# A change to a kernel

A Trainium2 kernel in Tile. Each change is traced through the code before it is run; then its result is given, and at the end why.

## The inputs

From the reference program:

~~~python
D_MODEL = 1024
BATCH = 1
SEQ = 1024
DEPTH = 1
CHUNK = 64
N_LEFT_CHUNKS = 8
BAND = (N_LEFT_CHUNKS + 1) * CHUNK
ATT_HEADS = 8
ATT_HEAD_DIM = 64
D_ATT = ATT_HEADS * ATT_HEAD_DIM
D_CONV = D_MODEL // 2
CONV_WIDTH = 3
MAX_REL = 128
N_REL = 2 * MAX_REL + 1
EPS = 1e-6
NEG_BIG = -1e30
IN_SIZES = (D_ATT, D_ATT, D_ATT, D_ATT, D_CONV, D_CONV, D_CONV, D_CONV, D_MODEL, D_MODEL)
IN_COLS = sum(IN_SIZES)
IN_SPLITS = tuple(int(s) for s in np.cumsum(IN_SIZES)[:-1])
N_MEM = 256
HEAD_DIM = 64
A_HEADS = 8
A_WIDTH = A_HEADS * HEAD_DIM
IDX_HEADS = 4
IDX_DIM = 64
TOPK_MAX = 256
B_HEADS = 4
B_VDIM = 2 * HEAD_DIM
B_WIDTH = B_HEADS * B_VDIM
MIX_WIDTH = A_WIDTH + B_WIDTH
IN_SIZES_2 = (A_WIDTH, HEAD_DIM, HEAD_DIM, IDX_HEADS * IDX_DIM, IDX_DIM, IDX_HEADS,
            2 * B_HEADS * HEAD_DIM, 2 * B_HEADS * HEAD_DIM, B_WIDTH)
IN_COLS_2 = sum(IN_SIZES_2)
X_HEADS = 4
X_HEAD_DIM = D_MODEL // X_HEADS
D_FF = 2816
CONV_W = 3
ROPE_THETA = 10000.0
Q_BLOCK = 128
def setup_inputs(seed=0):
    out = dict(first_inputs(seed))
    for name, value in second_inputs(seed + 1).items():
        if name != "x":
            out[name + "_2"] = value
    return out
def setup_inputs(seed=0):
    import zlib
    import numpy as np
    out = dict(_drawn_inputs(seed))
    spreads = {}
    factors = {'rel_bias': 6.65,
     'conv_b': 5.764,
     'g_mix_2': 2.784,
     'g_qa_2': 8.0,
     'g_ka_2': 8.0,
     'g_qb_2': 5.704,
     'g_kb_2': 5.765,
     'lam_k1_2': 8.0,
     'g_xattn_2': 8.0,
     'g_mem_2': 8.0,
     'g_xq_2': 8.0,
     'g_xk_2': 8.0,
     'g_ffn_2': 4.126,
     'conv_b_2': 5.611}
    for name, (base, spread) in spreads.items():
        noise = np.random.default_rng([zlib.crc32(name.encode()), seed]).standard_normal(out[name].shape)
        drawn = base * np.exp(spread * noise) if base else spread * noise
        out[name] = __import__('jax').numpy.asarray(drawn.astype(out[name].dtype))
    for name, factor in factors.items():
        out[name] = (out[name] * factor).astype(out[name].dtype)
    return out
~~~

## The kernel

This version passes the check below. Parts that the changes do not touch are left out, as marked.

~~~python
import math
from contextlib import ExitStack
from itertools import chain
import concourse.bass as bass
import concourse.tile as tile
from concourse import mybir
F32 = mybir.dt.float32
F32R = mybir.dt.float32r
I32 = mybir.dt.int32
BF16 = mybir.dt.bfloat16
U16 = mybir.dt.uint16
AF = mybir.ActivationFunctionType
OP = mybir.AluOpType
AX = mybir.AxisListType
PSUM = bass.MemoryType.PSUM
DRAM = bass.MemoryType.DRAM
EPS = 1e-6
NEG = -1e30
LOWEST = -1.0e38
BIG = 3.0e38
LAM_INIT = 0.8 - 0.6 * math.exp(-0.3 * 0)
GELU_C = math.sqrt(2.0 / math.pi)
GV = {}
# ... lines 24 to 28 left out
NGV = _o
BV = {}
# ... lines 31 to 34 left out
NBV = _o
def weave(main, fill, rate):
    m = f = 0.0
    alive = True
    for c in main:
        m += c
        while alive and f < rate * m:
            c2 = next(fill, None)
            if c2 is None:
                alive = False
            else:
                f += c2
    return fill
def later(tc, gen, n):
    while True:
        p = tc.cur_priority
        tc.cur_priority = p + n
        c = next(gen, None)
        tc.cur_priority -= n
        if c is None:
            return
        yield c
# ... lines 57 to 69 left out
def drain(*streams):
    for s in streams:
        for _ in s:
            pass
DEPTH = 2
LAG = 7
LAG2 = 7
GATE = 7
TURN = 2
SEL = range(3, 33, 3)
class Kernel:
    BUFS = {"U": 32, "P": 6, "PT": 4, "wr": 1, "wh": 2, "wl": 2, "st": 24, "st2": 2, "S": 2, "T": 2, "A": 1, "D": 1}
    PS = ("S", "T", "A", "D")
    def __init__(self, ctx, tc, I, out, stop=None):
        self.tc, self.nc, self.I, self.out, self.stop = tc, tc.nc, I, out, stop
        self.n = 0
        self.sb = ctx.enter_context(tc.tile_pool(name="sb", bufs=1))
        self.ps = ctx.enter_context(tc.tile_pool(name="ps", bufs=1, space=PSUM))
        self.dr = ctx.enter_context(tc.tile_pool(name="dr", bufs=1, space=DRAM))
        self.ptags = ["P"]
        self.pn = 0
        self.clock = self.hist_next = 0.0
        self.hist = []
    def t(self, tag, shape, dt=F32, name=None):
        self.n += 1
        pool = self.ps if tag in self.PS else self.sb
        return pool.tile(shape, dt, tag=tag, name=f"{name or tag}{self.n}", bufs=self.BUFS[tag])
    def big(self, tag, dt=F32):
        return self.t(tag, [128, 1024], dt)
    def st(self, n=32, dt=F32):
        return self.t("st", [128, 32], dt)[:, :n]
    def const(self, shape, dt=F32, name=None):
        self.n += 1
        return self.sb.tile(shape, dt, tag=f"c{self.n}", name=f"{name}{self.n}", bufs=1)
    def act(self, out, in_, f=AF.Copy, **kw):
        return self.nc.scalar.activation(out, in_, f, **kw)
    def tt(self, out, a, b, op):
        return self.nc.vector.tensor_tensor(out, a, b, op=op)
    def stt(self, out, a, s, b, op0, op1):
        return self.nc.vector.scalar_tensor_tensor(out, a, s, b, op0=op0, op1=op1)
    def ts(self, out, a, s1, s2, op0, op1=None, **kw):
        if op1 is None:
            return self.nc.vector.tensor_scalar(out, a, s1, None, op0=op0, **kw)
        return self.nc.vector.tensor_scalar(out, a, s1, s2, op0=op0, op1=op1, **kw)
    def split(self, hi, lo, src, scale=None):
        if scale is None:
            self.act(hi, src)
            self.tt(lo, src, hi.bitcast(F32), OP.subtract)
        else:
            self.act(hi, src, scale=scale)
            self.stt(lo, src, scale, hi.bitcast(F32), OP.mult, OP.subtract)
    def after(self, ins, gate):
        if gate is not None:
            self.tc.add_manual_dep(ins.ins, gate.ins.name,
                                   mybir.DependencyInfo(mybir.DependencyClass.Sync, mybir.DependencyReason.DATA),
                                   reason="load no earlier than its place")
    def load(self, x, ap, gate=None):
        self.after(self.nc.sync.dma_start(x, ap), gate)
        return x
    def ago(self, ns):
        for t, ins in reversed(self.hist):
            if t <= self.clock - ns:
                return ins
        return self.hist[0][1]
    def dspill(self, src):
        self.n += 1
        dt = self.dr.tile([128, 1024], F32, name=f"sp{self.n}", tag=f"sp{self.n}", bufs=1)
        self.nc.gpsimd.dma_start(dt, src)
        return dt
    pool_lo = False
    pre = {}
    def w(self, ap, tag="wr", gate=None):
        n = ap.shape[-1]
        raw = self.load(self.t(tag, [128, n]), ap, gate)
        hi = self.t("wh", [128, n], F32R)
        lo = self.t("wl", [128, n], F32R)
        self.act(hi, raw)
        if self.pool_lo:
            self.nc.gpsimd.tensor_tensor(lo, raw, hi.bitcast(F32), op=OP.subtract)
        else:
            self.tt(lo, raw, hi.bitcast(F32), OP.subtract)
        return hi, lo
    def mm(self, out, l, r, start, stop):
        self.last = self.nc.tensor.matmul(out, l, r, start=start, stop=stop, skip_group_check=True)
        self.clock += max(60.0, math.prod(r.shape[1:]) / (0.6 if l.dtype == F32 else 2.4))
        if self.clock > self.hist_next:
            self.hist.append((self.clock, self.last))
            self.hist_next = self.clock + 1000.0
        return self.last
    def mm3(self, out, lh, ll, rh, rl, start, stop):
        self.mm(out, lh, rh, start, False)
        self.mm(out, ll, rh, False, False)
        self.mm(out, lh, rl, False, stop)
    def dense(self, ps, w, x, half, wo=0, rot=0):
        wh, wl = w
        sl = slice(half * 512, half * 512 + 512)
        n = len(x)
        for k in range(n):
            kk = (k + rot) % n
            xh, xl = x[kk]
            c = wo + kk * 128
            self.mm3(ps, wh[:, c:c + 128], wl[:, c:c + 128], xh[:, sl], xl[:, sl], k == 0, k == n - 1)
    def dense_full(self, wap, x, w=None, wo=0, rot=0):
        if w is None:
            w = self.w(wap)
        ps = self.t("S", [128, 1024])
        for half in range(2):
            self.dense(ps[:, half * 512:half * 512 + 512], w, x, half, wo=wo, rot=rot)
        return ps
    def rsqrt(self, v, n):
        sh, y, g = self.st(n, I32), self.st(n), self.st(n)
        self.ts(sh, v.bitcast(I32), 1, None, OP.logical_shift_right)
        self.ts(y.bitcast(I32), sh, -1.0, float(0x5F3759DF), OP.mult, OP.add)
        for _ in range(3):
            self.stt(g, y, -0.5, y, OP.mult, OP.mult)
            self.tt(g, g, v, OP.mult)
            self.stt(y, g, 1.5, y, OP.add, OP.mult)
        return y
    def col_sums(self, acc, nt):
        ps = self.t("A", [128, 512])
        for j in range(nt):
            self.mm(ps[:, j:j + 1], acc[:, j * 128:j * 128 + 128], self.ones[:, 0:1], j == 0, j == nt - 1)
        return ps[:, :nt]
    def bcast(self, r, ps, n):
        for j in range(n):
            self.nc.tensor.transpose(ps[:, j * 128:j * 128 + 128], r[:, j:j + 1].to_broadcast([128, 128]), self.ident)
    def mean_rsqrt(self, ps, nt, inv):
        v = self.st(nt)
        self.ts(v, ps, inv, EPS, OP.mult, OP.add)
        return self.rsqrt(v, nt)
    def add_sq(self, acc, x, first, scale=None, pool=False):
        kw = {} if scale is None else {"scale": scale}
        if first:
            self.act(acc, x, AF.Square, **kw)
        else:
            sq = self.big("P")[:, :acc.shape[-1]]
            self.act(sq, x, AF.Square, **kw)
            if pool:
                self.nc.gpsimd.tensor_tensor(acc, acc, sq, op=OP.add)
            else:
                self.tt(acc, acc, sq, OP.add)
    def gv(self, name, k):
        return self.gvec[:, GV[name] + k:GV[name] + k + 1]
    def dump(self, tiles):
        for k, x in enumerate(tiles):
            self.nc.sync.dma_start(self.out[k], x)
        return True
    def dump_hl(self, pairs):
        for k, (hi, lo) in enumerate(pairs):
            x = self.big("P")
            self.tt(x, hi.bitcast(F32), lo.bitcast(F32), OP.add)
            self.nc.sync.dma_start(self.out[k], x)
        return True
    def setup(self):
        nc, I = self.nc, self.I
        self.gvec = self.const([128, NGV], name="gvec")
        nc.scalar.dma_start(self.gvec, I["gv"])
        bv = self.bvec = self.const([128, NBV], name="bvec")
        nc.scalar.dma_start(bv, I["bv"].to_broadcast([128, NBV]))
        self.posi = self.const([128, 8], I32, name="posi")
        nc.scalar.dma_start(self.posi, I["pos"])
        self.ident = self.const([128, 128], name="ident")
        nc.gpsimd.memset(self.ident, 0.0)
        nc.gpsimd.affine_select(self.ident, self.ident, pattern=[[-1, 128]], compare_op=OP.not_equal, fill=1.0,
                                base=0, channel_multiplier=1)
        self.ones = self.const([128, 1], name="ones")
        nc.gpsimd.memset(self.ones, 1.0)
        self.cs = self.const([128, 2, 8, 32], name="cs")
        self.neg = self.const([128, 1], name="neg")
        nc.gpsimd.memset(self.neg, NEG)
        self.junk = {"a": self.const([128, 1024], mybir.dt.int8, name="jka"),
                     "d": self.const([128, 1024], BF16, name="jkd")}
    def rope_base(self):
        pf = self.st(8)
        self.nc.vector.tensor_copy(pf, self.posi)
        v3 = lambda: self.big("PT")[:, :256].rearrange("p (t d) -> p t d", t=8)
        ang = v3()
        for t in range(8):
            self.ts(ang[:, t, :], self.bvec[:, BV["fr"]:BV["fr"] + 32], pf[:, t:t + 1], None, OP.mult)
        tp = 2.0 * math.pi
        c1 = 6.28125
        c2 = float.fromhex("0x1.fb4p-10")
        c3 = tp - c1 - c2
        for s, (q, add) in enumerate(((0.25, math.pi / 2), (0.0, 0.0))):
            kk, rr = v3(), v3()
            self.ts(kk, ang, 1.0 / tp, q, OP.mult, OP.add)
            self.ts(kk, kk, 12582912.0, 12582912.0, OP.add, OP.subtract)
            self.stt(rr, kk, -c1, ang, OP.mult, OP.add)
            self.stt(rr, kk, -c2, rr, OP.mult, OP.add)
            self.stt(rr, kk, -c3, rr, OP.mult, OP.add)
            if add:
                self.ts(rr, rr, add, None, OP.add)
            self.ts(rr, rr, 3.1415925, -3.1415925, OP.min, OP.max)
            self.act(self.cs[:, s], rr, AF.Sin)
# ... lines 264 to 287 left out
    def mem_kv(self, d):
# ... lines 289 to 303 left out
        for h in range(4):
# ... lines 305 to 326 left out
            T = self.t("T", [128, 512])
# ... lines 328 to 365 left out
    def scores(self, S, w, q, khs, koff):
        n = 1 if w <= 512 else 2
        c = w // n
        v = S.rearrange("p (n x) -> p n x", n=2)[:, :n, :c]
        for b in range(n):
            for z, k in enumerate(khs):
                self.mm(v[:, b, :], q, k[:, koff + b * c:koff + b * c + c], z == 0, z == len(khs) - 1)
        return v, n, c
    def put_q(self, Q, src, cols, scale=None):
        for a in range(2):
            o, p = slice(64 * a, 64 * a + 64), slice(64 - 64 * a, 128 - 64 * a)
            if scale is None:
                self.act(Q[a][o, cols], src[o])
                self.tt(Q[a][p, cols], src[o], Q[a][o, cols].bitcast(F32), OP.subtract)
            else:
                self.act(Q[a][o, cols], src[o], scale=scale)
                self.stt(Q[a][p, cols], src[o], scale, Q[a][o, cols].bitcast(F32), OP.mult, OP.subtract)
    def move_q(self, Q, src, cols, scale=None):
        n = cols.stop - cols.start
        hi, dma = Q[0][:, cols], self.nc.sync.dma_start
        lo = self.big("PT")[:, :n].bitcast(F32R)
        self.split(hi, lo, src, scale)
        f = lambda x: x.bitcast(F32)
        dma(f(Q[1][0:64, cols]), f(hi[64:]))
        dma(f(Q[1][64:128, cols]), f(lo[64:]))
        dma(f(hi[64:]), f(lo[:64]))
    def put_k(self, K, src, cols):
        self.split(K[0][0][:, cols], K[0][1][:, cols], src)
        f = lambda x: x.bitcast(F32)
        for z in range(2):
            x, y = K[0][z][:, cols], K[1][z][:, cols]
            self.nc.sync.dma_start(f(y[0:64]), f(x[64:]))
            self.nc.sync.dma_start(f(y[64:]), f(x[64:]))
            self.nc.sync.dma_start(f(x[64:]), f(x[:64]))
    def soft(self, v, n, c, add, scale=None):
        tag = self.ptags[self.pn % len(self.ptags)]
        self.pn += 1
        P = self.big(tag)
# ... lines 404 to 413 left out
    def transposed(self, bl):
        T = self.t("T", [128, 512])
        for j, b in enumerate(bl):
            self.nc.tensor.transpose(T[:, j * 128:j * 128 + 128], b, self.ident)
        n = len(bl) * 128
        PT = self.t("PT", [128, 2, 512], F32R)
        self.split(PT[:, 0, :n], PT[:, 1, :n], T[:, :n])
        return PT
    def put_R(self, r):
        for half in range(2):
            ps = self.t("T", [128, 512])
            self.bcast(r[:, half * 4:half * 4 + 4], ps, 4)
            self.act(self.R[:, half * 512:half * 512 + 512], ps)
# ... lines 427 to 448 left out
    def v_heads(self, g, hn, small=False):
        V = [self.t("U", [128, 2, 4, 2, 64], F32R) for _ in range(4)]
        for t0, nt, ps in self.tok_group(lambda kh: self.I["wv1"][g, kh], hn, 256, small=small, inner=small):
            for t in range(t0, t0 + nt):
                d = V[t // 2][:, t % 2]
                self.split(d[:, :, 0], d[:, :, 1], ps[:, t - t0].rearrange("p (h d) -> p h d", h=4), scale=self.rx[:, t:t + 1])
        return V
    def times_R(self, ps, sl, tag="PT"):
        x = self.big(tag)[:, sl.start - sl.start:sl.stop - sl.start]
        self.tt(x, ps, self.R[:, sl], OP.mult)
        return x
    def qk_proj(self, pr, hn, res):
        Q = [self.big("U", F32R) for _ in range(2)]
        w = self.w(self.I["w1"][pr])
        for half in range(2):
            sl = slice(half * 512, half * 512 + 512)
            ps = self.t("D", [128, 512])
            self.dense(ps, w, hn, half)
            self.put_q(Q, self.times_R(ps, sl), sl, scale=0.125)
            yield 5200
        K = [[self.big("U", F32R) for _ in range(2)] for _ in range(2)]
        w = self.w(self.I["w1"][4 + pr])
        for half in range(2):
            sl = slice(half * 512, half * 512 + 512)
            ps = self.t("D", [128, 512])
            self.dense(ps, w, hn, half)
            self.put_k(K, self.times_R(ps, sl), sl)
            yield 5200
        res[pr] = (Q, K)
    def qk_start(self, w, hn, res):
        Q = [self.big("U", F32R) for _ in range(2)]
        K = [[self.big("U", F32R) for _ in range(2)] for _ in range(2)]
        ps = [self.t("S", [128, 1024]) for _ in range(2)]
        for k in range(8):
            xh, xl = hn[k]
            for z in range(2):
                wh, wl = [x[:, k * 128:k * 128 + 128] for x in w[z]]
                for half in range(2):
                    sl = slice(half * 512, half * 512 + 512)
                    self.mm3(ps[z][:, sl], wh, wl, xh[:, sl], xl[:, sl], k == 0, k == 7)
        for half in range(2):
            sl = slice(half * 512, half * 512 + 512)
            self.put_q(Q, self.times_R(ps[0][:, sl], sl), sl, scale=0.125)
            self.put_k(K, self.times_R(ps[1][:, sl], sl), sl)
        res[0] = (Q, K)
    def z_gate(self, p, hn, att, attg):
        w = self.w(self.I["w1"][8 + p])
        hi, lo = self.big("U", F32R), self.big("U", F32R)
        for half in range(2):
            sl = slice(half * 512, half * 512 + 512)
            z = self.t("D", [128, 512])
            self.dense(z, w, hn, half)
            z = self.times_R(z, sl, "P")
            th = self.big("P")[:, :512]
            self.act(th, z, AF.Tanh, scale=0.5)
            self.stt(th, th, 1.0, z, OP.add, OP.mult)
            self.tt(th, th, att[p][:, sl], OP.mult)
            self.split(hi[:, sl], lo[:, sl], th, scale=0.5)
            yield 5200
        attg[p] = [self.dspill(x.bitcast(F32)) for x in (hi, lo)]
    def band_scores(self, h, g, Q, K, bias):
        Ps, rs, j0s = [], self.st(), []
        for u in range(2):
            i = 2 * g + u
            j0 = max(0, i - 4)
            w = (i - j0 + 1) * 128
            S = self.t("S", [128, 1024])
            v, n, c = self.scores(S, w, Q[:, i * 128:i * 128 + 128], K, j0 * 128)
            P, r1 = self.soft(v, n, c, bias[:, 640 - w:])
            self.nc.vector.reciprocal(rs[:, u:u + 1], r1)
            Ps.append(P)
            j0s.append(j0)
        return Ps, rs, j0s
    def band_out(self, h, g, V, at, Ps, rs, j0s):
        a = h % 2
        o, p = slice(64 * a, 64 * a + 64), slice(64 - 64 * a, 128 - 64 * a)
        i0 = 2 * g
        order = []
        if j0s[1] > j0s[0]:
            order.append((j0s[0], 0))
        order.append((i0 + 1, 1))
        for j in range(j0s[1], i0 + 1):
            order += [(j, 0), (j, 1)]
        blocks = [Ps[u][:, (j - j0s[u]) * 128:(j - j0s[u]) * 128 + 128] for j, u in order]
        O = self.t("A", [128, 512])
        first = True
        for b0 in range(0, len(blocks), 4):
            PT = self.transposed(blocks[b0:b0 + 4])
            od = order[b0:b0 + 4]
            b = 0
            while b < len(od):
                j, u = od[b]
                wide = 2 if b + 1 < len(od) and od[b + 1][0] == j else 1
                for s in range(2):
                    self.mm(O[:, u * 128:u * 128 + wide * 128], V[0][j // 2][:, j % 2, V[1]].rearrange("p s d -> p (s d)"),
                            PT[:, s, b * 128:b * 128 + wide * 128], first, False)
                    first = False
                b += wide
            yield 870
        self.bcast(rs, O[:, 256:512], 2)
        c2 = self.t("st2", [128, 256])
        self.act(c2[o], O[p, :256])
        self.tt(c2[o], O[o, :256], c2[o], OP.add)
        self.tt(at[o, i0 * 128:i0 * 128 + 256], c2[o], O[o, 256:512], OP.mult)
        yield 200
    def band_pair(self, pr, QK, V, at):
        Q, K = QK
        todo = [(a, g) for a in range(2) for g in range(4)]
        bias, prev = {}, None
        def get_bias(a):
            h = 2 * pr + a
            b = self.big("P")[:, :640]
            self.load(b, self.I["biasT"][h], self.ago(3000))
            self.nc.gpsimd.memset(b[0:64, 576:640], NEG)
            self.nc.gpsimd.memset(b[64:128, 0:64], NEG)
            bias[a] = b
        get_bias(0)
        for a, g in todo + [(None, None)]:
            cur = None
            if a is not None:
                cur = (a, g) + self.band_scores(2 * pr + a, g, Q[a], K[a], bias[a])
                if g == 1 and a == 0:
                    get_bias(1)
                yield 1000
            if prev is not None:
                pa, pg, Ps, rs, j0s = prev
                yield from self.band_out(2 * pr + pa, pg, (V, 2 * (pr % 2) + pa), at, Ps, rs, j0s)
            prev = cur
    def block1(self):
        I = self.I
        self.gate = None
        self.R = self.const([128, 1024], name="R")
        w = [self.w(I["w1"][0])]
        hn = self.x_load(lambda: w.append(self.w(I["w1"][4], tag="P")))
        if self.stop == "hn":
            return self.dump_hl(hn)
        att, attg, qk = {}, {}, {}
        self.qk_start(w, hn, qk)
        self.pre = {kh: self.w(I["wv1"][0, kh], gate=self.gate0) for kh in range(2)}
        V = {0: self.v_heads(0, hn, small=True)}
        V1 = [self.dspill(x.rearrange("p a b c d -> p (a b c d)").bitcast(F32)) for x in self.v_heads(1, hn)]
        def fill(p):
            if p:
                yield from self.z_gate(p - 1, hn, att, attg)
            if p < 3:
                yield from self.qk_proj(p + 1, hn, qk)
        for p in range(4):
            if p == 2:
                V[1] = [self.t("U", [128, 2, 4, 2, 64], F32R) for _ in range(4)]
                for x, d in zip(V[1], V1):
                    self.load(x.rearrange("p a b c d -> p (a b c d)").bitcast(F32), d, self.ago(3000))
            att[p] = self.big("U")
            self.after(self.nc.gpsimd.memset(att[p][:, 0:8], 0.0), self.ago(0))
            drain(weave(self.band_pair(p, qk.pop(p), V[p // 2], att[p]), fill(p), 1.2))
        drain(self.z_gate(3, hn, att, attg))
        if self.stop == "att":
            return self.dump([att[p] for p in range(4)])
        for p in range(4):
            hl = [self.big("U", F32R) for _ in range(2)]
            for x, d in zip(hl, attg[p]):
                self.load(x.bitcast(F32), d, self.ago(4000))
            attg[p] = hl
        attg = [attg[p] for p in range(4)]
        if self.stop == "attg":
            return self.dump_hl(attg)
        self.rope_base()
        mt = [self.big("U" if d < 6 else "P") for d in range(8)]
        whole = slice(0, 1024)
        def gates(c0, wname, src, first):
            wy = None
            for d in range(8):
                g = self.dense_full(I["w1"][c0 + d], hn)
                th = self.times_R(g, whole, "P")
                self.act(th, th, AF.Tanh, scale=0.5)
                if d % 2 == 0:
                    wy = self.w(I[wname][d // 2])
                y = self.dense_full(None, src, w=wy, wo=(d % 2) * 512)
                if first:
                    self.stt(mt[d], th, 1.0, y, OP.add, OP.mult)
                else:
                    self.stt(th, th, 1.0, y, OP.add, OP.mult)
                    self.tt(mt[d], mt[d], th, OP.add)
        gates(28, "wao", attg, True)
        convg = []
        R2 = self.big("PT")
        self.act(R2, self.R, AF.Square)
        for d in range(4):
            gc = self.dense_full(I["w1"][16 + d], hn)
            u1 = self.big("PT")
            self.act(u1, gc)
            u = self.dense_full(I["w1"][20 + d], hn)
            self.tt(u1, u, u1, OP.mult)
            self.tt(u1, u1, R2, OP.mult)
            t0 = self.big("P")
            cw = lambda j: self.gvec[:, GV["cw1"] + 4 * j + d:GV["cw1"] + 4 * j + d + 1]
            self.act(t0, u1, AF.Identity, scale=cw(2), bias=self.gv("cb1", d))
            self.stt(t0[:, 1:], u1[:, :1023], cw(1), t0[:, 1:], OP.mult, OP.add)
            self.stt(t0[:, 2:], u1[:, :1022], cw(0), t0[:, 2:], OP.mult, OP.add)
            gb = self.dense_full(I["w1"][12 + d], hn)
            self.tt(t0, t0, gb, OP.mult)
            self.nc.gpsimd.tensor_tensor(t0, t0, self.R, op=OP.mult)
            z = self.times_R(self.dense_full(I["w1"][24 + d], hn), whole)
            th = self.big("P")
            self.act(th, z, AF.Tanh, scale=0.5)
            self.stt(th, th, 1.0, z, OP.add, OP.mult)
            self.tt(t0, t0, th, OP.mult)
            hi, lo = self.big("U", F32R), self.big("U", F32R)
            self.split(hi, lo, t0, scale=0.5)
            convg.append((hi, lo))
        if self.stop == "convg":
            return self.dump_hl(convg)
        gates(36, "wco", convg, False)
        if self.stop == "m":
            return self.dump(mt)
        ms = []
        for d in range(8):
            tag = "PT" if d < 2 else "U"
            hi, lo = self.big(tag, F32R), self.big(tag, F32R)
            self.split(hi, lo, mt[d], scale=0.5)
            ms.append((hi, lo))
        acc1, acc2 = self.big("P"), self.big("P")
        fgm = self.const([128, 8], name="fgm")
        self.tt(fgm, self.gvec[:, GV["final"]:GV["final"] + 8], self.gvec[:, GV["mix"]:GV["mix"] + 8], OP.mult)
        self.x1, self.hn2 = [], []
        for d in range(8):
            x = self.load(self.big("P"), I["xT"][d], self.ago(8000))
            ps = self.dense_full(I["wo1"][d], ms)
            self.tt(x, x, ps, OP.add)
            hi, lo = self.big("U", F32R), self.big("U", F32R)
            self.split(hi, lo, x, scale=fgm[:, d:d + 1])
            self.hn2.append((hi, lo))
            self.add_sq(acc1, x, d == 0)
            self.add_sq(acc2, x, d == 0, scale=self.gv("final", d))
            self.x1.append(self.dspill(x))
        if self.stop == "x1":
            return self.dump(self.x1)
        self.acc12 = acc1, acc2
    def rms1(self):
        v = self.v12 = self.st(24)
        self.ts(v[:, :8], self.col_sums(self.acc12[0], 8), 1.0 / 1024, EPS, OP.mult, OP.add)
        self.nc.vector.reciprocal(v[:, 16:24], v[:, :8])
    def rms2(self):
        v = self.v12
        self.r1 = self.const([128, 8], name="r1")
        self.r12 = self.const([128, 8], name="r12")
        self.stt(v[:, 8:16], self.col_sums(self.acc12[1], 8), 1.0 / 1024, v[:, 16:24], OP.mult, OP.mult)
        self.ts(v[:, 8:16], v[:, 8:16], EPS, None, OP.add)
        r = self.rsqrt(v[:, :16], 16)
        self.nc.vector.tensor_copy(self.r1, r[:, :8])
        self.tt(self.r12, r[:, :8], r[:, 8:], OP.mult)
    def rope_tab(self, g):
        t = self.t("PT", [128, 2, 8, 64])
        for half in range(2):
# ... lines 702 to 712 left out
    def rope(self, ps, t0, nt, nh, tab, outs, norm=False, rq=None):
# ... lines 714 to 729 left out
        A = tab[:, 0, t0:t0 + nt][:, :, None, :].to_broadcast([128, nt, nh, 64])
        self.tt(a, raw, A, OP.mult)
        for z in range(2):
            d, e = slice(32 * z, 32 * z + 32), slice(32 - 32 * z, 64 - 32 * z)
            B = tab[:, 1, t0:t0 + nt, d][:, :, None, :].to_broadcast([128, nt, nh, 32])
# ... lines 735 to 743 left out
    def v_split(self, ps, t0, nt, dst):
        for t in range(nt):
            self.split(dst[:, t, 0], dst[:, t, 1], ps[:, t], scale=self.r12[:, t0 + t:t0 + t + 1])
    def mixer(self):
        nc, I = self.nc, self.I
# ... lines 749 to 762 left out
        KI = [self.big("U", F32R) for _ in range(2)]
        KA = [self.big("U", F32R) for _ in range(2)]
        VA = self.big("U", F32R)
        for t0, nt, ps in self.tok_group(lambda kh: I["w2b"][kh], hn2, 196, then=lambda kh: I["w2i"][kh], mid={(0, 7): self.rms1, (1, 1): self.rms2}):
# ... lines 767 to 769 left out
            for K, c, tab, nm in ((KI, 0, tab_i, False), (KA, 64, tab_k, True)):
                ko = self.big("P")[:, :256].rearrange("p (t h d) -> p t h d", t=4, h=1)
                self.rope(ps[:, :, c:c + 64], t0, nt, 1, tab, [(ko, slice(0, 1))], norm=nm)
                T = self.t("T", [128, 512])
# ... lines 774 to 780 left out
        QI = [self.big("U", F32R) for _ in range(4)]
        groups = [lambda kh, n=n, g=g: I[n][g, kh] for n in ("w2q", "w2k", "w2v", "w2a") for g in range(2)]
        for t0, nt, ps in self.tok_group(lambda kh: I["w2i"][kh], hn2, 256, then=groups[0]):
            qo = self.big("P")
            self.rope(ps, t0, nt, 4, tab_i, [(qo.rearrange("p (t h d) -> p t h d", t=4, h=4), slice(0, 4))])
            for pr in range(2):
                T = self.t("T", [128, 512])
# ... lines 788 to 799 left out
        def index():
            for i in range(7, 1, -1):
                w = (i + 1) * 128
                sc = self.SC[i]
                for h in range(4):
                    S = self.t("S", [128, 1024])
# ... lines 806 to 822 left out
        def some(n):
            for _ in range(n):
                if steps:
                    self.topk_step(steps.pop(0))
        rqb = [self.const([128, 8, 8], name="rqb") for _ in range(2)]
        rqa = [self.const([128, 8, 8], name="rqa") for _ in range(2)]
        QB, KB, QA, VB = {}, {}, {}, {}
# ... lines 830 to 862 left out
        def mask(i):
            if not um:
                um.append((self.t("U", [128, 2048], BF16), [0]))
            u, c = um[-1]
            w = (i + 1) * 128
            if c[0] + w > 2048:
                um.append((self.t("U", [128, 2048], BF16), [0]))
                u, c = um[-1]
            self.M[i] = u[:, c[0]:c[0] + w]
            c[0] += w
# ... lines 873 to 879 left out
        def select():
            while steps:
                some(1)
                yield 1
            for _ in fin:
                yield 1
# ... lines 886 to 893 left out
        OB = []
# ... lines 895 to 907 left out
        KA, VA = [], self.big("U", F32R)
# ... lines 909 to 912 left out
        OA = []
# ... lines 914 to 952 left out
    ACT_TILES = (5, 6, 7)
    def topk_init(self):
        nc = self.nc
        C = self.const([128, 6], I32, name="C")
# ... lines 957 to 964 left out
        F = self.st(6, I32)
# ... lines 966 to 972 left out
    def counts(self, SD):
        C, cnt, lim = self.tk
        for i in range(2, 8):
            w, j = (i + 1) * 128, i - 2
            if i in self.ACT_TILES:
                self.act(self.junk["a"][:, :w], self.SC[i], AF.Sign, scale=-1.0, bias=C[:, j:j + 1].bitcast(F32),
                         accum_out=cnt[:, j:j + 1])
            else:
                self.nc.vector.tensor_scalar(self.junk["d"][:, :w], SD[i], C[:, j:j + 1].bitcast(F32), None,
                                             op0=OP.is_lt, op1=OP.add, accum_out=cnt[:, j:j + 1])
    def topk_step(self, b):
        C, cnt, lim = self.tk
        self.counts(self.SH if b >= 16 else self.SC)
        acc, g = self.st(6, I32), self.st(6)
        self.tt(g, cnt, lim, OP.is_gt)
        self.ts(acc, g, float(1 << b), float(1 << b >> 1), OP.mult, OP.add)
        self.tt(C, C, acc, OP.bitwise_xor)
    def topk_final(self):
        nc = self.nc
        C = self.tk[0]
# ... lines 993 to 1018 left out
    def diff_prep(self, h, qd, kd):
        Q = [self.big("U", F32R) for _ in range(2)]
        K = [[self.big("U", F32R) for _ in range(2)] for _ in range(2)]
        for src, isq in ((qd, True), (kd, False)):
            x = self.load(self.big("U"), src, self.ago(6000))
            for half in range(2):
                T = self.t("T", [128, 512])
# ... lines 1026 to 1034 left out
    def diff_scores(self, h, i, Q, K, rqb):
# ... lines 1036 to 1038 left out
        for m in range(2):
            S = self.t("S", [128, 1024])
# ... lines 1041 to 1050 left out
    def diff_out(self, h, i, e1, st, VB, Y, ss):
        O = self.t("A", [128, 512])
        last = None
        for j0 in list(range(0, i + 1, 4)) + [None]:
            cur = None
            if j0 is not None:
                js = range(j0, min(j0 + 4, i + 1))
                T = self.t("T", [128, 512])
# ... lines 1059 to 1061 left out
                PT = self.big("PT")
# ... lines 1063 to 1077 left out
    def diff_end(self, Y, ss):
        self.ts(ss, ss, 1.0 / 128, EPS, OP.mult, OP.add)
        r = self.rsqrt(ss, 8)
        self.ts(r, r, 1.0 - LAM_INIT, None, OP.mult)
        Y3 = Y.rearrange("p (t d) -> p t d", t=8)
        self.tt(Y3, Y3, r[:, :, None].to_broadcast([128, 8, 128]), OP.mult)
        return Y3
    def diff_turn(self, Y3, OB):
        hi, lo = self.big("U", F32R), self.big("U", F32R)
        for half in range(2):
            T = self.t("T", [128, 512])
            for t in range(4):
                self.nc.tensor.transpose(T[:, t * 128:t * 128 + 128], Y3[:, half * 4 + t], self.ident)
            cols = slice(half * 512, half * 512 + 512)
            self.split(hi[:, cols], lo[:, cols], T)
        OB.append((hi, lo))
    def diff(self, qk0, QB, KB, VB, rqb, OB, sel):
        from collections import deque
        qk, vb, heads, ahead, turn = {0: qk0}, {0: VB[0]}, {}, deque(), None
        n = 0
        for h, i in [(h, i) for h in range(4) for i in range(8)] + [(None, None)] * DEPTH:
            if h is not None:
                if i == 0:
                    heads[h] = (self.big("U"), self.st(8))
                ahead.append((h, i) + self.diff_scores(h, i, *qk[h], rqb))
                n += 1
                if n in SEL:
# ... lines 1105 to 1116 left out
            if i == 3 and h < 3:
                qk[h + 1] = self.diff_prep(h + 1, QB[h + 1], KB[h + 1])
                vb[h + 1] = vb[h] if h != 1 else [self.load(self.big("U"), VB[1][q], self.ago(6000)) for q in range(2)]
        self.diff_turn(turn[1], OB)
    def dsa_prep(self, i, QA):
        qx = self.big("U")[:, :512]
        for h2 in range(4):
            self.load(qx[:, h2 * 128:h2 * 128 + 128], QA[h2][:, i * 128:i * 128 + 128], self.ago(5000))
        T = self.t("T", [128, 512])
        for pr in range(4):
            self.nc.tensor.transpose(T[:, pr * 128:pr * 128 + 128], qx[:, pr * 128:pr * 128 + 128], self.ident)
        Qt = self.big("U", F32R)
        Q = [Qt[:, :512], Qt[:, 512:]]
        self.put_q(Q, T, slice(0, 512))
        return Q
    def dsa_scores(self, i, a, Q, KA, rqa, res):
# ... lines 1133 to 1135 left out
        for pr in range(4):
            h = 2 * pr + a
            S = self.t("S", [128, 1024])
# ... lines 1139 to 1145 left out
    def dsa_out(self, i, a, Ps, rs, VA, OA):
        O = self.t("A", [128, 512])
# ... lines 1148 to 1159 left out
        R = self.t("T", [128, 512])
# ... lines 1161 to 1168 left out
    def dsa(self, QA, KA, VA, rqa, out, sel):
        OA = [self.big("U") for _ in range(4)]
        Q = {0: self.dsa_prep(0, QA)}
        res = {}
        prev = None
        for i, a in [(i, a) for i in range(8) for a in range(2)] + [(None, None)]:
            A = iter(()) if i is None else self.dsa_scores(i, a, Q[i], KA, rqa, res)
            B = iter(()) if prev is None else self.dsa_out(*prev, *res.pop(prev), VA, OA)
# ... lines 1177 to 1187 left out
        for pr in range(4):
# ... lines 1189 to 1192 left out
            out.append((hi, lo))
    def cross_q(self, h, hn, res):
        q, sqs = [], []
        for c in range(2):
# ... lines 1197 to 1199 left out
            for half in range(2):
                sl = slice(half * 512, half * 512 + 512)
                ps = self.t("DA"[half], [128, 512])
                self.dense(ps, w, hn, half)
                self.split(hi[:, sl], lo[:, sl], ps)
                self.act(sq[:, sl], ps, AF.Square)
# ... lines 1206 to 1209 left out
        v = self.st(8)
        self.tt(v, self.col_sums(sqs[0], 8), self.r3[:, 8:], OP.mult)
        self.ts(v, v, 1.0 / 256, EPS, OP.mult, OP.add)
        r = self.rsqrt(v, 8)
        rr = self.const([128, 16], name="rr")
        self.stt(rr[:, 0:8], r, 1.0 / 16, self.r3[:, :8], OP.mult, OP.mult)
        self.ts(rr[:, 8:16], rr[:, 0:8], -1.0, None, OP.mult)
        res[h] = (q, rr)
        yield 500
    def cross_att(self, h, q, rr, out):
        km, vm = self.big("U", F32R), self.big("U", F32R)
        self.load(km.bitcast(F32), self.kmem[h], self.ago(8000))
        self.load(vm.bitcast(F32), self.vmem[h], self.ago(8000))
        km = km.rearrange("p (c s d) -> p c s d", c=2, s=2)
        vm = vm.rearrange("p (t s d) -> p t s d", t=2, s=2)
        o = [self.big("U") for _ in range(2)]
        for half in range(2):
            Pv = self.big("P").rearrange("p (i x) -> p i x", i=4)
            S = self.t("S", [128, 1024])
            st = self.st()
            for u in range(4):
                i = half * 4 + u
                isl = slice(i * 128, i * 128 + 128)
                for c in range(2):
                    qh, ql = q[c]
                    self.mm3(S[:, u * 256:u * 256 + 256], qh[:, isl], ql[:, isl], km[:, c, 0], km[:, c, 1],
                             c == 0 and u % 2 == 0, c == 1)
            self.nc.vector.reduce_max(st[:, 0:4], S.rearrange("p (i x) -> p i x", i=4), axis=AX.X)
            self.tt(st[:, 4:8], st[:, 0:4], rr[:, 8 + half * 4:12 + half * 4], OP.mult)
            for u in range(4):
                i = half * 4 + u
                self.act(Pv[:, u], S[:, u * 256:u * 256 + 256], AF.Exp, scale=rr[:, i:i + 1], bias=st[:, 4 + u:5 + u],
                         accum_out=st[:, 8 + u:9 + u])
            self.nc.vector.reciprocal(st[:, 12:16], st[:, 8:12])
            self.tt(Pv, Pv, st[:, 12:16][:, :, None].to_broadcast([128, 4, 256]), OP.mult)
            yield 2600
            PT = [self.transposed([Pv[:, u, t * 128:t * 128 + 128] for u in range(4)]) for t in range(2)]
            for c in range(2):
                O = self.t("T", [128, 512])
                for t in range(2):
                    self.mm3(O, vm[:, t, 0, c * 128:c * 128 + 128], vm[:, t, 1, c * 128:c * 128 + 128],
                             PT[t][:, 0], PT[t][:, 1], t == 0, t == 1)
                self.act(o[c][:, half * 512:half * 512 + 512], O)
            yield 3500
        out += o
    def cross(self):
        I = self.I
        qs, out = {}, []
        drain(self.cross_q(0, self.hn3, qs))
        for h in range(4):
            fill = self.cross_q(h + 1, self.hn3, qs) if h < 3 else iter(())
            drain(weave(self.cross_att(h, *qs[h], out), fill, 2.2))
            drain(fill)
        res = []
        for k in range(8):
            hi, lo = self.big("U", F32R), self.big("U", F32R)
            self.split(hi, lo, out[k])
            res.append((hi, lo))
        acc = self.big("PT")
        self.h2, self.hn4 = [], []
        for d in range(8):
            x = self.load(self.big("U"), self.h1[d], self.ago(8000))
            ps = self.dense_full(I["wxo"][d], res)
            self.tt(x, x, ps, OP.add)
            self.h2.append(x)
            hi, lo = self.big("U", F32R), self.big("U", F32R)
            self.split(hi, lo, x, scale=self.gv("ffn", d))
            self.hn4.append((hi, lo))
            self.add_sq(acc, x, d == 0)
        if self.stop == "h2":
            return self.dump(self.h2)
        r = self.mean_rsqrt(self.col_sums(acc, 8), 8, 1.0 / 1024)
        self.put_R(r)
    def ffn(self):
        nc, I = self.nc, self.I
        h2, hn, R = self.h2, self.hn4, self.R
        def up(f):
            cw = lambda j: self.gvec[:, GV["cw2"] + 22 * j + f:GV["cw2"] + 22 * j + f + 1]
            ps = self.dense_full(I["wf1"][f], hn)
            a = self.big("PT")
            self.tt(a, ps, R, OP.mult)
            t = self.big("P")
            self.act(t, a, AF.Identity, scale=cw(2), bias=self.gv("cb2", f))
            self.stt(t[:, 1:], a[:, :1023], cw(1), t[:, 1:], OP.mult, OP.add)
            self.stt(t[:, 2:], a[:, :1022], cw(0), t[:, 2:], OP.mult, OP.add)
            u = self.big("PT")
            self.act(u, t, AF.Square)
            self.ts(u, u, 0.044715, 1.0, OP.mult, OP.add)
            self.tt(u, u, t, OP.mult)
            self.act(u, u, AF.Tanh, scale=GELU_C)
            self.stt(t, u, 1.0, t, OP.add, OP.mult)
            self.tt(t, t, R, OP.mult)
            g = self.dense_full(I["wf1"][22 + f], hn)
            self.tt(t, t, g, OP.mult)
            hi, lo = self.big("U", F32R), self.big("U", F32R)
            self.split(hi, lo, t, scale=0.5)
            return hi, lo
        def down(c, fs):
            for q in range(2):
                w = self.w(I["wf2"][c, q])
                for dd in range(4):
                    ps = self.dense_full(None, fs, w=w, wo=dd * 256)
                    d = q * 4 + dd
                    self.tt(h2[d], h2[d], ps, OP.add)
                    if c == 10:
                        nc.sync.dma_start(self.out[d], h2[d])
        prev = None
        for c in range(11):
            fs = [up(2 * c), up(2 * c + 1)]
            if prev is not None:
                down(c - 1, prev)
            prev = fs
        down(10, prev)
def build(ctx, tc, I, out, stop=None):
    k = Kernel(ctx, tc, I, out, stop)
    E = mybir.EngineType
    ctx.enter_context(tc.manual_schedule(engines={E.PE}))
    k.setup()
    if stop == "rope":
        k.rope_base()
        k.nc.sync.dma_start(out[0, :, :512].rearrange("p (s t d) -> p s t d", s=2, t=8), k.cs)
        return
    if k.block1() or k.mixer() or k.cross():
        return
    k.ffn()
def pack_stat(w, per=1):
    import numpy as np
    K, M = w.shape
    a = w.reshape(K // 128, 128, M // (128 * per), per, 128).transpose(2, 1, 3, 0, 4)
    return np.ascontiguousarray(a).reshape(M // (128 * per), 128, -1)
def pack_mov(w, n=256):
    import numpy as np
    K, M = w.shape
    a = w.reshape(2, 4, 128, M // n, n).transpose(3, 0, 2, 1, 4)
    return np.ascontiguousarray(a).reshape(M // n, 2, 128, 4 * n)
FREQ = [1.0, 0.7498942017555237, 0.5623413324356079, 0.4216965138912201, 0.3162277638912201, 0.23713736236095428,
        0.17782793939113617, 0.1333521455526352, 0.10000000149011612, 0.07498941570520401, 0.05623412877321243,
        0.04216964915394783, 0.03162277862429619, 0.0237137358635664, 0.017782794311642647, 0.01333521492779255,
        0.009999999776482582, 0.007498942315578461, 0.005623413249850273, 0.0042169648222625256,
        0.003162277862429619, 0.0023713738191872835, 0.0017782794311642647, 0.0013335214462131262,
        0.0010000000474974513, 0.0007498941849917173, 0.000562341301701963, 0.00042169648804701865,
        0.0003162277862429619, 0.0002371373848291114, 0.00017782794020604342, 0.0001333521504420787]
def layout(inp):
    import numpy as np
    a = {n: np.asarray(v) for n, v in inp.items()}
    c = np.ascontiguousarray
    r = {}
    r["xT"] = c(a["x"][0].T).reshape(8, 128, 1024)
    r["memT"] = c(a["mem_2"][0].T).reshape(8, 128, 256)
    r["pos"] = c(a["positions_2"].reshape(8, 128).T)
    col = lambda v: v.reshape(-1, 128).T
    r["gv"] = c(np.concatenate([
        col(a["norm_g"][0]), col(a["final_norm_g"]), col(a["g_mix_2"][0]), col(a["g_xattn_2"][0]), col(a["g_mem_2"][0]),
        col(a["g_ffn_2"][0]), col(a["conv_w"][0].reshape(-1)), col(a["conv_b"][0]), col(a["conv_w_2"][0].reshape(-1)),
        col(a["conv_b_2"][0]), col(a["g_xq_2"][0]), col(a["g_xk_2"][0])], axis=1))
    r["bv"] = c(np.concatenate([a["g_qa_2"][0], a["g_ka_2"][0], a["g_qb_2"][0], a["g_kb_2"][0],
                                np.array(FREQ, np.float32)])[None])
    r["lv"] = c(np.concatenate([a["lam_q1_2"][0], a["lam_k1_2"][0], a["lam_q2_2"][0], a["lam_k2_2"][0]])[None])
    idx = np.clip(np.arange(128)[:, None] + 512 - np.arange(640)[None, :], -128, 128) + 128
    r["biasT"] = c(a["rel_bias"][0][:, idx])
    w = a["w_in"][0]
    r["w1"] = pack_stat(np.concatenate([w[:, :1024], w[:, 1536:]], axis=1))
    r["wv1"] = pack_mov(w[:, 1024:1536])
    r["wao"] = pack_stat(a["w_att_out"][0], 2)
    r["wco"] = pack_stat(a["w_conv_out"][0], 2)
    r["wo1"] = pack_stat(a["w_out"][0])
    r["wkv"] = np.stack([pack_mov(a["w_xk_2"][0]), pack_mov(a["w_xv_2"][0])])
    w = a["w_in_2"][0]
    r["w2b"] = pack_mov(np.concatenate([w[:, 896:960], w[:, 512:640], w[:, 960:964]], axis=1), 196)[0]
    r["w2i"] = pack_mov(w[:, 640:896])[0]
    r["w2q"] = pack_mov(w[:, 964:1476])
    r["w2k"] = pack_mov(w[:, 1476:1988])
    r["w2v"] = pack_mov(w[:, 1988:2500])
    r["w2a"] = pack_mov(w[:, 0:512])
    r["wo2"] = pack_stat(a["w_out_2"][0])
    r["wxq"] = pack_stat(a["w_xq_2"][0])
    r["wxo"] = pack_stat(a["w_xo_2"][0])
    r["wf1"] = pack_stat(a["w_ffn_in_2"][0])
    w = a["w_ffn_out_2"][0].reshape(11, 2, 128, 2, 4, 128).transpose(0, 3, 2, 4, 1, 5)
    r["wf2"] = c(w).reshape(11, 2, 128, 1024)
    return r
def kernel(**inputs):
    import numpy as _np
    import concourse.bacc as _bacc
    import concourse.tile as _tile
    from concourse.bass_utils import run_bass_kernel_spmd as _run
    nc = _bacc.Bacc("TRN2", target_bir_lowering=False, num_devices=1)
    arrays = {f"in_{n}": v for n, v in layout(inputs).items()}
    I = {n: nc.dram_tensor(f"in_{n}", arrays[f"in_{n}"].shape, mybir.dt.from_np(arrays[f"in_{n}"].dtype),
                           kind="ExternalInput").ap() for n in [k[3:] for k in arrays]}
    out = nc.dram_tensor("out_0", (8, 128, 1024), F32, kind="ExternalOutput").ap()
    with _tile.TileContext(nc) as tc, ExitStack() as ctx:
        build(ctx, tc, I, out)
    r = _run(nc, [arrays], core_ids=[0])
    got = r.results[0]["out_0"]
    return _np.ascontiguousarray(got.reshape(1024, 1024).T)[None]
~~~

## The check

Each version is built for the chip and then run in the instruction-level simulator with its race detector on. The run must end, and the outputs must be finite and agree with the reference within bounds. A version can fail by a data race, a semaphore race, a deadlock, NaN or inf, wrong values, a read of memory that it has not written, or a refusal by the build. The simulator fills memory that was never written with NaN and refuses most reads of bytes that still belong to an earlier tile. Tile gives a tile its slot at its first write; tiles of one tag take their slots in the order in which the code first writes them, while other ready work may be reordered; a deadlock over slots is found when the kernel is built.

## Change 1, to the kernel above

~~~diff
--- before.py
+++ after.py
@@ -1323,7 +1323,7 @@
 def build(ctx, tc, I, out, stop=None):
     k = Kernel(ctx, tc, I, out, stop)
     E = mybir.EngineType
-    ctx.enter_context(tc.manual_schedule(engines={E.PE}))
+    ctx.enter_context(tc.manual_schedule(engines={E.DVE, E.Activation}))
     k.setup()
     if stop == "rope":
         k.rope_base()
~~~

### Trace

1. The diff has one hunk, in `build`. `tc.manual_schedule(engines={E.PE})` becomes `tc.manual_schedule(engines={E.DVE, E.Activation})`. VectorE and ScalarE are now held to the order in which the code writes their instructions, and TensorE is handed to the priority scheduler. No shape, tag, `BUFS` count, bank or index is altered. Everything turns on slot order per tag and on which engine may run ahead.

2. Operand legality: no operand moves engine, so nothing can be refused on that ground. `E.DVE` and `E.Activation` are engine names of the same enum. No space total changes.

3. TensorE freed: can matmuls of shared banks be reordered? `col_sums` starts only at `j == 0`, and `band_out` sets `first` once for tile `O`. The Trainium skill's PSUM page says a matmul without `first_mm` adds where the bit is set, so running j=1 ahead of j=0 could add onto stale data. Equal readiness would be settled by priority, which follows code order here. This is possible harm, not shown harm, and it stays open.

4. ScalarE and VectorE held: does any place need them to run ahead of code order to free a slot? Tag `P` has 6 slots, so `band_pair` woven with `z_gate` is tried first. The fill runs when 1.2·m exceeds f. Main costs give m = 1000, 2000, 2870, 3070, 4070, 4940; `z_gate` steps therefore land at m=1000 and m=4940.

5. At m=4940, P holds g=2 (2 tiles), g=1 (2 tiles) and two biases, which is 6. `z` waits for g=1's tiles. Their 7 blocks make two `transposed` calls. The first one's split is already earlier in the code, so a `T` slot exists for the remaining 3 transposes, which need neither held engine. The P slots are freed by TensorE alone, assuming `soft` draws from `["P"]` (its tag list is visible only as initialised). That place closes.

6. Tag `U`, 32 slots, in `block1` for p=0, taking `hn` as 16 U tiles (`x_load` is left out): 16 + 4 for V + 6 for Q/K + 1 for `att` = 27, plus 2 for the next Q, then 4 for the next K. The K step comes at m=8750, after the a=0, g=3 scores, so `Q[0]` and the two `K[0]` tiles are finished. That makes 30, which fits.

7. `ffn`: `h2` 8 + `hn4` 16 + `prev` 4 + new `fs` 4 = 32. It fits exactly, and `down` releases `prev` before the next pair is written.

8. The end of `cross`: `res` is 8 pairs of `self.big("U", F32R)`, 16 slots. Each trip then takes `x = self.load(self.big("U"), ...)` and `hi, lo = self.big("U", F32R), self.big("U", F32R)`. `x` goes into `self.h2` and the pair into `self.hn4`; both live into `ffn`, so none is released in the loop. Every trip's `dense_full(I["wxo"][d], res)` reads all 16 `res` tiles, so none of those is released before d=7's matmuls.
   Trip d=0: 16+3 = 19. Trip d=2: 25. Trip d=4: 31. Trip d=5: `x` takes slot 32, and `hi` has no slot.

9. How could this pass before? The d=5 add `self.tt(x, x, ps, OP.add)` needs no new U slot and releases its `S`. `S` has 2 slots, so d=6 and d=7 can both be multiplied into PSUM before `hi` of d=5 exists. After d=7's matmuls the 16 `res` slots return. That requires `self.w` for d=6 and d=7 to run early: `self.act(hi, raw)` on ScalarE and `self.tt(lo, raw, ...)` on VectorE, both ahead of d=5's split. Free ScalarE and VectorE could do that, and TensorE in code order had only these matmuls next.

10. After the change: ScalarE's order is `act` for w5, then `self.act(hi, src, scale=scale)` for d=5, the `add_sq` Square, then `act` for w6. The d=5 split waits for a U slot. A U slot needs d=7's matmuls, which need w7, whose ScalarE cast is behind the waiting split. The cycle is closed. Can freed TensorE break it? No: dense for d=6 needs `wh` of d=6. Can another U tile be released? The 32 are 16 `res`, 6 `x` and 10 `hi`/`lo`, all with later readers. Any extra live U tile would only bring the stop sooner.

11. Remaining places: the `x1` loop in `block1` holds 12 U tiles of `ms` plus 16 of `hn2`, 28, and closes. `diff`, `dsa` and the woven selection are partly left out, so nothing is claimed there.

12. Weighing: the cycle in `cross` follows on every schedule that holds ScalarE to code order, and slot deadlocks are found while building, ahead of any numeric effect from step 3. The forecast is a deadlock over tag `U`. The remaining doubt is how strictly the builder holds the named engines.

Verdict before the run: it deadlocks (chance of passing: 5 in 100).

### Result

The version deadlocked.

~~~text
DeadlockException: Deadlock detected!
Tile wr2890_16475 (needed by I-16476, InstDMACopy from kernel.py::127) is waiting for a slot of tag 'wr' of pool 'sb' (bufs=1); all of that tag's slots are held by wr2882_16410.
Tile U2878_16401 (needed by I-16403, InstActivation from kernel.py::105) is waiting for a slot of tag 'U' of pool 'sb' (bufs=32); all of that tag's slots are held by U2817_15987, U2818_15988, U2819_15991, U2820_15992, U2821_15995, U2822_15996, U2823_15999, U2824_16000, U2825_16003, U2826_16004, U2827_16007, U2828_16008, U2829_16011, U2830_16012, U2831_16015, U2832_16016, U2834_16020, U2839_16078, U2840_16079, U2841_16083, U2846_16141, U2847_16142, U2849_16148, U2854_16206, U2855_16207, U2857_16213, U2862_16271, U2863_16272, U2865_16278, U2870_16336, U2871_16337, U2873_16343.
If the tiles on a line above must be live at the same time, raise bufs= for their tag or give some of them another tag.
  line 1401, in kernel: with _tile.TileContext(nc) as tc, ExitStack() as ctx:
~~~

## Why change 1 failed

Another version passed the same check. Against the failing version:

~~~diff
--- before.py
+++ after.py
@@ -583,7 +583,8 @@
         if self.stop == "hn":
             return self.dump_hl(hn)
         att, attg, qk = {}, {}, {}
-        self.qk_start(w, hn, qk)
+        with self.tc.manual_schedule(engines={mybir.EngineType.PE}):
+            self.qk_start(w, hn, qk)
         self.pre = {kh: self.w(I["wv1"][0, kh], gate=self.gate0) for kh in range(2)}
         V = {0: self.v_heads(0, hn, small=True)}
         V1 = [self.dspill(x.rearrange("p a b c d -> p (a b c d)").bitcast(F32)) for x in self.v_heads(1, hn)]
@@ -1322,8 +1323,6 @@
         down(10, prev)
 def build(ctx, tc, I, out, stop=None):
     k = Kernel(ctx, tc, I, out, stop)
-    E = mybir.EngineType
-    ctx.enter_context(tc.manual_schedule(engines={E.DVE, E.Activation}))
     k.setup()
     if stop == "rope":
         k.rope_base()
~~~

In `cross`, each trip of the `wxo` loop takes three `U` tiles: `x = self.load(self.big("U"), ...)` and `hi, lo`. They all live on in `self.h2` and `self.hn4`. All 16 `res` tiles are read by every `dense_full(I["wxo"][d], res)`, so none is free before the matmuls of d=7. After the `x` of d=5 the count is 16 + 5·3 + 1 = 32, which is exactly the holder list. U2878, wanted by an activation, is `hi` of d=5.

With ScalarE held to code order, the cast `self.act(hi, raw)` of w6 stands behind that waiting split. Counting tile names on from U2873, wr2882 is the raw weight of d=6. With one `wr` slot it stays there uncast, so wr2890, the weight of d=7, cannot load. Hence d=7 never multiplies and `res` never frees its slots.

The rule is that an engine under `manual_schedule` issues in code order. It comes from the code and the message.

The second hunk is the cure: without `engines={E.DVE, E.Activation}` the casts of w6 and w7 may pass the waiting split. In the original kernel the same loop was protected by free ScalarE and VectorE, with two `S` slots to hold d=6 and d=7.

On a chip. The build stops while the instructions are being ordered, so no program exists and nothing reaches a chip.

The trace in hindsight. Step 10 decided it, on the counts of steps 8 and 9: 19, 25 and 31, then `x` of d=5 as the 32nd, recount correctly and match the holder list. Step 10 left out the single `wr` slot, which the message reports as a wait too. The doubt in step 12, how strictly the named engines are held, is settled: ScalarE was held. The possible fault of step 3, freed TensorE reordering `col_sums`, is left open by the deadlock; the passing version also leaves TensorE free there, since only `qk_start` is held, and it passed. Step 6 rested on the left-out `x_load`, and step 5 on the printed tag list without the body of `soft`.

To carry over. When a change pins an engine to code order, find each loop whose live tiles fill a tag before its last trip, and check whether the instruction waiting for a slot now stands, on that engine, ahead of work whose completion frees the slots.
